# A change to a kernel

A Trainium2 kernel in raw Bass. Each change is traced through the code before it is run; then its result is given, and at the end why.

## The inputs

From the reference program:

~~~python
D_MODEL = 1024
BATCH = 1
SEQ = 128
DEPTH = 2
DEC_BATCH = 1
DEC_SEQ = 256
PAST_LEN = 128
GRID_W = 64
Q_BLOCK = 128
ROPE_THETA = 10000.0
RMS_EPS = 1e-6
LN_EPS = 1e-5
CONV_CH = D_MODEL // 2
CONV_WIDTH = 31
CONV_PAD = CONV_WIDTH // 2
HEAD_DIM = 64
GQA_HEADS = (D_MODEL // 2) // HEAD_DIM
GQA_KV_HEADS = 2
GQA_GROUP = GQA_HEADS // GQA_KV_HEADS
EVEN_SPLITS = [2 * CONV_CH, 2 * CONV_CH + GQA_HEADS * HEAD_DIM, 2 * CONV_CH + (GQA_HEADS + GQA_KV_HEADS) * HEAD_DIM]
EVEN_IN = 2 * CONV_CH + (GQA_HEADS + 2 * GQA_KV_HEADS) * HEAD_DIM
EVEN_OUT = CONV_CH + GQA_HEADS * HEAD_DIM
DIFF_HD = 64
DIFF_HEADS = (D_MODEL // 2) // (2 * DIFF_HD)
DIFF_W = DIFF_HEADS * 2 * DIFF_HD
LAMBDA_INIT = 0.8 - 0.6 * math.exp(-0.3 * 1)
MLA_HEADS = 8
MLA_NOPE = 64
MLA_ROPE = 32
MLA_QK = MLA_NOPE + MLA_ROPE
MLA_V = 64
MLA_Q_RANK = 256
MLA_KV_RANK = 128
ODD_SPLITS = [DIFF_W, 2 * DIFF_W, 3 * DIFF_W, 3 * DIFF_W + MLA_Q_RANK, 3 * DIFF_W + MLA_Q_RANK + MLA_KV_RANK]
~~~

The reference program's inputs, by name, type and shape:

~~~text
x_prompt: float32 [1, 128, 1024]
x_sample: float32 [1, 256, 1024]
cache_l0_gqa_k: float32 [1, 128, 2, 64]
cache_l0_gqa_v: float32 [1, 128, 2, 64]
cache_l1_diff_k: float32 [1, 128, 4, 2, 64]
cache_l1_diff_v: float32 [1, 128, 4, 128]
cache_l1_mla_ckv: float32 [1, 128, 128]
cache_l1_mla_krope: float32 [1, 128, 32]
c: float32 [1, 1024]
c_ctx: float32 [1024]
l0_ada_w: float32 [1024, 6144]
l0_ada_b: float32 [6144]
l0_norm1_g: float32 [1024]
l0_norm2_g: float32 [1024]
l0_w_in: float32 [1024, 1792]
l0_conv_dw_w: float32 [31, 512]
l0_conv_dw_b: float32 [512]
l0_conv_ln_g: float32 [512]
l0_conv_ln_b: float32 [512]
l0_q_norm_g: float32 [64]
l0_k_norm_g: float32 [64]
l0_w_out: float32 [1024, 1024]
l0_ffn_w1: float32 [1024, 2816]
l0_ffn_w3: float32 [1024, 2816]
l0_ffn_w2: float32 [2816, 1024]
l1_ada_w: float32 [1024, 6144]
l1_ada_b: float32 [6144]
l1_norm1_g: float32 [1024]
l1_norm2_g: float32 [1024]
l1_w_in: float32 [1024, 1952]
l1_diff_q_norm_g: float32 [64]
l1_diff_k_norm_g: float32 [64]
l1_lambda_q1: float32 [64]
l1_lambda_k1: float32 [64]
l1_lambda_q2: float32 [64]
l1_lambda_k2: float32 [64]
l1_diff_subln_g: float32 [128]
l1_mla_q_a_norm_g: float32 [256]
l1_mla_w_qb: float32 [256, 768]
l1_mla_kv_a_norm_g: float32 [128]
l1_mla_w_kvb: float32 [128, 1024]
l1_mla_q_norm_g: float32 [96]
l1_mla_k_norm_g: float32 [96]
l1_w_out: float32 [1024, 1024]
l1_router_w: float32 [1024, 8]
l1_moe_w1: float32 [8, 1024, 1408]
l1_moe_w3: float32 [8, 1024, 1408]
l1_moe_w2: float32 [8, 1408, 1024]
~~~

## The kernel

This version passes the check below. Parts that the changes do not touch are left out, as marked.

~~~python
import math
from contextlib import ExitStack
import numpy as np
import concourse.bass as bass
from concourse import mybir
F32 = mybir.dt.float32
F32R = mybir.dt.float32r
U32 = mybir.dt.uint32
ACT = mybir.ActivationFunctionType
ALU = mybir.AluOpType
AX = mybir.AxisListType
P = 128
D = 1024
KD = D // P
NT = 3
TOK = NT * P
NC = 512
CT = NC // P
CW = 31
PAD = CW // 2
CSEG = [(PAD, 0, P), (3 * PAD + P, P, 2 * P)]
CLEN = 4 * PAD + TOK
COUT = CLEN - 2 * PAD
HD = 64
DIFF_W = 512
MLA_H, NOPE, ROPE, VD, QR, KVR = 8, 64, 32, 64, 256, 128
QK = NOPE + ROPE
LAMBDA_INIT = 0.8 - 0.6 * math.exp(-0.3 * 1)
NE = 8
FE = 1408
FT = FE // P
FC = 4
FN = FE // FC
YC = 4
YN = D // YC
RMS_EPS = 1e-6
LN_EPS = 1e-5
R = 2
S = 2
SLOT = KD * FN
assert SLOT == FT * YN
AHEAD = S - 1
C_ID, C_LN = 0, 128
C_COS, C_SIN = 256, 384
C_COSR, C_SINR = 512, 576
C_SEL, C_SELB = 640, 642
C_IOTA, C_EPS = 898, 906
C_END = 908
def constants():
# ... lines 50 to 54 left out
    col = np.tile(np.arange(64), n // 64).astype(np.float32)
# ... lines 56 to 66 left out
    c[[0, 1, 4], C_SELB:C_SELB + P] = 1.0
    c[[2, 3, 4], C_SELB + P:C_SELB + 2 * P] = 1.0
    c[:, C_IOTA:C_IOTA + NE] = np.arange(NE)
    c[:, C_EPS] = RMS_EPS
    c[:, C_EPS + 1] = LN_EPS
    return c
def trunk_step(nc, A, out):
    ctx = ExitStack()
    with ctx:
        def sb(name, shape, dt=F32):
            return ctx.enter_context(nc.sbuf_tensor(name, shape, dt))
        def sem(name):
            return ctx.enter_context(nc.semaphore(name))
        x = sb("x", [P, NT, D])
        hTh = sb("hTh", [P, KD, TOK], F32R)
        hTl = sb("hTl", [P, KD, TOK], F32R)
        work = sb("work", [P, NT * FE])
        raw = sb("raw", [P, R, SLOT])
        Wh = sb("Wh", [P, S, SLOT], F32R)
        Wl = sb("Wl", [P, S, SLOT], F32R)
        gate_b = sb("gate_b", [P, 2, 2, D])
        cst = sb("cst", [P, C_END])
        hf = sb("hf", [P, 2, TOK])
        scr = sb("scr", [P, 1024])
        csil = sb("csil", [P, 2 * KD])
        chl = sb("chl", [P, KD, P], F32R)
# ... lines 93 to 97 left out
        comb = sb("comb", [P, NT, NE])
        comb_e = sb("comb_e", [P, NT])
        mx8 = sb("mx8", [P, NT, 8])
        ix8 = sb("ix8", [P, NT, 8], U32)
        ix8f = sb("ix8f", [P, NT, 8])
        rt = sb("rt", [P, 64])
        marks = sb("marks", [P, 64])
        cckv = sb("cckv", [P, KVR])
        ckr = sb("ckr", [P, ROPE])
        def phase(*specs):
            with ExitStack() as own:
                return [own.enter_context(nc.sbuf_tensor(n, s, d)) for n, s, d in specs]
        stage, stage_w = phase(("stage", [P, P], F32), ("stage_w", [P, P], F32))
# ... lines 111 to 113 left out
            ("qT0", [P, 4, TOK], F32), ("kT0", [P, 4 * P], F32), ("PT0", [P, 2, TOK], F32),
            ("ck0", [P, P], F32), ("cv0", [P, P], F32))
        gTh, gTl = phase(("gTh", [P, FT, TOK], F32R), ("gTl", [P, FT, TOK], F32R))
        zd, qT1, kT1, PT1, cdk, cdv = phase(
            ("zd", [P, NT, 3 * DIFF_W], F32), ("qT1", [P, 4, TOK], F32), ("kT1", [P, 4, 4 * P], F32),
            ("PT1", [P, 2, TOK], F32), ("cdk", [P, DIFF_W], F32), ("cdv", [P, DIFF_W], F32))
        kv, kT2, qT2, PT2 = phase(
            ("kv", [P, 4, 1024], F32), ("kT2", [P, 8, 4 * P], F32), ("qT2", [P, 8, TOK], F32),
            ("PT2", [P, 2, TOK], F32))
        xn = work[:, 0:NT * D].rearrange("p (t n) -> p t n", t=NT)
        gt = work[:, :].rearrange("p (t n) -> p t n", t=NT)
        zm = work[:, 0:NT * 416].rearrange("p (t n) -> p t n", t=NT)
        ktmp = work[:, 1248:2784].rearrange("p (b n) -> p b n", b=2)
        osb = work[:, 1248:1760]
        od = work[:, 1760:2016]
# ... lines 129 to 132 left out
        ident = cst[:, C_ID:C_ID + P]
# ... lines 134 to 136 left out
        G = {}
        at = 0
# ... lines 139 to 145 left out
        V_N = {(0, 0): 16, (0, 1): 24, (1, 0): 32, (1, 1): 40}
        V_DWB, V_LNG, V_LNB = 48, 52, 56
        psA = [ctx.enter_context(nc.psum_tensor(f"psA{i}", [P, 512], F32)) for i in range(3)]
        psB = [ctx.enter_context(nc.psum_tensor(f"psB{i}", [P, 512], F32)) for i in range(3)]
        psT = [ctx.enter_context(nc.psum_tensor(f"psT{i}", [P, 512], F32)) for i in range(2)]
# ... lines 151 to 153 left out
        def unit(kt, n, *pieces):
            units.append((pieces, kt, n))
        base = {}
        for l in range(2):
# ... lines 158 to 180 left out
            for j in range(YC):
                unit(KD, YN, (0, w_out[:, :, j * YN:(j + 1) * YN]))
            if l == 1:
                base["router"] = len(units)
                unit(KD, NE, (0, rows(A["l1_router_w"])))
            base["ffn", l] = len(units)
            for i in range(2 if l == 0 else NE):
                for j in range(3 * FC):
                    unit(KD if j < 2 * FC else FT, FN if j < 2 * FC else YN, (0, None))
        n_units = len(units)
        ffn_w = [
            (A["l0_ffn_w1"].rearrange("(k p) (e n) -> e p k n", p=P, e=2),
             A["l0_ffn_w3"].rearrange("(k p) (e n) -> e p k n", p=P, e=2),
# ... lines 194 to 198 left out
        landed, count = [], [0] * R
        for u, (pieces, _, _) in enumerate(units):
            count[u % R] += 16 * len(pieces)
            landed.append(count[u % R])
        def raw_of(u):
            _, kt, n = units[u]
            return raw[:, u % R, 0:kt * n]
        def hi_of(u):
            _, kt, n = units[u]
            return Wh[:, u % S, 0:kt * n]
        def lo_of(u):
            _, kt, n = units[u]
            return Wl[:, u % S, 0:kt * n]
        def by_k(view, u):
            return view.rearrange("p (k n) -> p k n", k=units[u][1])
        first = {}
        groups = {"A": 0, "B": 0, "T": 0}
        def takes(name, a=0, b=0, t=0):
            first[name] = dict(groups)
            groups["A"] += a
            groups["B"] += b
            groups["T"] += t
        takes("setup", t=2)
        for l in range(2):
# ... lines 223 to 236 left out
                takes("prep2", t=14)
                takes("attend2", a=24, b=3, t=24 + NT)
            takes(("out", l), b=NT * YC)
            takes(("norm", l, 1), t=KD)
            if l == 1:
                takes("router", b=NT)
            k = 2 if l == 0 else NE
            takes(("ffn", l), a=12 * k, b=24 * k, t=FT * k)
        raw_landed = [sem(f"raw_landed{i}") for i in range(R)]
        hi_ready = sem("hi_ready")
        lo_ready = sem("lo_ready")
        psA_full, psA_free = sem("psA_full"), sem("psA_free")
        psB_full, psB_free = sem("psB_full"), sem("psB_free")
        psT_full, psT_free = sem("psT_full"), sem("psT_free")
# ... lines 251 to 273 left out
        x_added = sem("x_added")
# ... lines 275 to 277 left out
        comb_ready = sem("comb_ready")
        logit_e = sem("logit_e")
        router_in = sem("router_in")
        lam_in = sem("lam_in")
        lam_e = sem("lam_e")
        gT_hi = sem("gT_hi")
        conv_chain = sem("conv_chain")
        def wait(eng, s, v):
            if not isinstance(v, int) or v > 0:
                eng.wait_ge(s, v)
        H, at = {}, 0
        for name, n in (("norm0", KD), ("att0", NT), ("conv", CT), ("norm1", KD), ("norm2", KD),
                        ("att1", NT), ("latT", 3), ("att2", NT), ("norm3", KD)):
            H[name] = at
            at += n
        last_group = {}
        for l in range(2):
            for u in range(24):
                last_group[base["ada", l] + u] = ("B", first["ada", l]["B"] + u)
            for j in range(YC):
                last_group[base["out", l] + j] = ("B", first["out", l]["B"] + NT * j + NT - 1)
            f = first["ffn", l]
            for i in range(2 if l == 0 else NE):
                for j in range(3 * FC):
                    if j < 2 * FC and j % 2 == 0:
                        g = ("A", f["A"] + 12 * i + NT * (j // 2) + NT - 1)
                    elif j < 2 * FC:
                        g = ("B", f["B"] + 24 * i + NT * (j // 2) + NT - 1)
                    else:
# ... lines 307 to 319 left out
        TGROUPS = {2: (0, 1), 4: (2, 3, 4), 6: (5, 6, 7), 8: (8, 9, 10)}
# ... lines 321 to 323 left out
            return first[f"attend{a}"]["T"] + s + sum(otile_at(t) <= s for t in range(NT - 1))
        def otgroup(a, t):
            f = first[f"attend{a}"]["T"]
            return f + otile_at(t) + t if t < NT - 1 else f + 8 * NT + NT - 1
        def ckvT(h):
            return h[:, 6:8, :].rearrange("p a b -> p (a b)")[:, 0:4 * P]
        def yv(c):
            return cpad[:, c, 0:TOK]
        qm = work[:, 1248:3552].rearrange("p (t n) -> p t n", t=NT)
        SS, RT, RC = 96, 112, 128
        def keys_of(t):
            return [0] if t == 0 else [1, 2, 3]
        def key_cols(t):
            return (0, P) if t == 0 else (P, 4 * P)
        def head0(s):
# ... lines 339 to 356 left out
        ATT = [
# ... lines 358 to 361 left out
        NS = 8 * NT
# ... lines 363 to 369 left out
        def _(sp):
            def load(u, i=0, j=0, view=None):
                _, kt, n = units[u + j]
                wait(sp, lo_ready, u + j + 12 * i - R + 1)
                dst = by_k(raw_of(u + j), u + j)
                if view is not None:
                    sp.dma_start(dst, view).then_inc(raw_landed[(u + j) % R], 16)
                    return
                pieces = units[u + j][0]
                for c, src in pieces:
                    sp.dma_start(dst[:, :, c:c + n // len(pieces)], src).then_inc(raw_landed[(u + j) % R], 16)
            def load_ffn(l, i):
                w1, w3, w2 = ffn_w[l]
                for j in range(3 * FC):
                    if j < 2 * FC:
                        c = j // 2
                        view = (w1, w3)[j % 2][i, :, :, c * FN:(c + 1) * FN]
                    else:
                        c = j - 2 * FC
                        view = w2[i, :, :, c * YN:(c + 1) * YN]
                    load(base["ffn", l], i, j, view)
            sp.dma_start(stage[0:KD, :], A["c_ctx"].rearrange("(k p) -> k p", p=P)).then_inc(const_in, 16)
            sp.dma_start(stage[KD:2 * KD, :], A["c"].rearrange("b (k p) -> (b k) p", p=P)).then_inc(const_in, 16)
            sp.dma_start(cst[:, :], A["consts"]).then_inc(const_in, 16)
            for (l, w), r in V_N.items():
                sp.dma_start(stage[r:r + KD, :],
                             A[f"l{l}_norm{w + 1}_g"].rearrange("(k p) -> k p", p=P)).then_inc(const_in, 16)
            for name, r in (("l0_conv_dw_b", V_DWB), ("l0_conv_ln_g", V_LNG), ("l0_conv_ln_b", V_LNB)):
                sp.dma_start(stage[r:r + CT, :], A[name].rearrange("(k p) -> k p", p=P)).then_inc(const_in, 16)
            sp.dma_start(stage_w[0:CW * CT, :],
                         A["l0_conv_dw_w"].rearrange("w (k p) -> (w k) p", p=P)).then_inc(const_in, 16)
            for l in range(2):
                for u in range(base["ada", l], base["ffn", l]):
                    load(u)
                with sp.Fori(0, 2 if l == 0 else NE) as i:
                    load_ffn(l, i)
            sp.wait_ge(x_added, 12 * (2 + 2 + NE))
            sp.dma_start(out[0][0], x[:, 0, :]).then_inc(y_out, 16)
            sp.dma_start(out[1][0].rearrange("(t p) n -> p t n", p=P), x[:, 1:NT, :]).then_inc(y_out, 16)
            sp.wait_ge(y_out, 32)
            sp.wait_ge(state_out, 16 * 6)
        @block.gpsimd
        def _(pool):
            pool.dma_start(x[:, 0, :], A["x_prompt"][0]).then_inc(x_in, 16)
            pool.dma_start(x[:, 1:NT, :], A["x_sample"][0].rearrange("(t p) n -> p t n", p=P)).then_inc(x_in, 16)
            for name, view in G.items():
                pool.dma_start(view, A[name].partition_broadcast(P)).then_inc(gains_in, 16)
            pool.dma_start(cckv[:, :], A["cache_l1_mla_ckv"][0]).then_inc(cache_in, 16)
            pool.dma_start(ckr[:, :], A["cache_l1_mla_krope"][0]).then_inc(cache_in, 16)
            def bias_row(l):
                wait(pool, psB_free, first["ada", l]["B"])
                pool.wait_ge(psT_full, first["ada", l]["T"])
                pool.dma_start(mrow[4:5, :], A[f"l{l}_ada_b"].rearrange("(a n) -> a n", a=1)).then_inc(bias_in, 16)
            def mods_done(l):
                pool.wait_ge(psB_free, first["mods", l]["B"] + 8)
                pool.wait_ge(psT_free, first["mods", l]["T"] + 1)
            def add(b, i=0):
                for j in range(YC):
                    for t in range(NT):
                        pool.wait_ge(psB_free, b + j * NT + t + 1 + 24 * i)
                        dst = x[:, t, j * YN:(j + 1) * YN]
                        pool.tensor_tensor(dst, dst, ytmp[:, t, :], ALU.add).then_inc(x_added, 1)
            bias_row(0)
            mods_done(0)
            pool.dma_start(ck0[:, :], A["cache_l0_gqa_k"].rearrange("b s h d -> (b s) (h d)")).then_inc(cache_in, 16)
            pool.dma_start(cv0[:, :], A["cache_l0_gqa_v"].rearrange("b s h d -> (b s) (h d)")).then_inc(cache_in, 16)
            pool.memset(cpad[:, :, :], 0.0).then_inc(pool_chain, 1)
            pool.wait_ge(z_ready, 1)
            pool.dma_start(out[2].rearrange("b s h d -> (b s) (h d)"), zq[:, 0, 512:640]).then_inc(state_out, 16)
            pool.dma_start(out[3].rearrange("b s h d -> (b s) (h d)"), zq[:, 0, 640:768]).then_inc(state_out, 16)
            add(first["out", 0]["B"])
            with pool.Fori(0, 2) as i:
                add(first["ffn", 0]["B"] + 12, i)
            bias_row(1)
            mods_done(1)
            pool.dma_start(cdk[:, :], A["cache_l1_diff_k"].rearrange("b s h j d -> (b s) (h j d)")).then_inc(cache_in, 16)
            pool.dma_start(cdv[:, :], A["cache_l1_diff_v"].rearrange("b s h d -> (b s) (h d)")).then_inc(cache_in, 16)
            pool.wait_ge(state_out, 32)
            pool.wait_ge(z_ready, 4)
            pool.dma_start(out[4].rearrange("b s h j d -> (b s) (h j d)"), zd[:, 0, 512:1024]).then_inc(state_out, 16)
            pool.dma_start(out[5].rearrange("b s h d -> (b s) (h d)"), zd[:, 0, 1024:1536]).then_inc(state_out, 16)
            pool.wait_ge(state_out, 64)
            pool.wait_ge(z_ready, 7)
            pool.dma_start(out[6][0], zm[:, 0, QR:QR + KVR]).then_inc(state_out, 16)
            pool.dma_start(out[7][0], zm[:, 0, QR + KVR:416]).then_inc(state_out, 16)
            add(first["out", 1]["B"])
            with pool.Fori(0, NE) as i:
                add(first["ffn", 1]["B"] + 12, i)
        @block.scalar
        def _(act):
            chain = [0]
            def link(ins):
                chain[0] += 1
                ins.then_inc(act_chain, 1)
                act.wait_ge(act_chain, chain[0])
            def split_hi(u, i=0, per=12):
# ... lines 466 to 470 left out
                elif not isinstance(i, int):
                    act.wait_ge(psB_full, last_group[u - S + per][1] + 1 + per * (i - 1))
                act.copy(hi_of(u), raw_of(u)).then_inc(hi_ready, 1)
            def step(u):
                if u + AHEAD < n_units:
# ... lines 476 to 526 left out
            def ffn(l):
                u0, f, k = base["ffn", l], first["ffn", l], (2 if l == 0 else NE)
                act.wait_ge(state_out, 32)
                with act.Fori(0, k) as i:
                    for j in range(3 * FC):
                        if j + AHEAD < 3 * FC:
                            split_hi(u0 + j + AHEAD, i)
                        elif l == 0:
                            split_hi(u0 + j + AHEAD, i)
                        else:
                            with act.If(i < k - 1):
                                split_hi(u0 + j + AHEAD, i)
                        if j < 2 * FC and j % 2 == 0:
                            for t in range(NT):
                                g = f["A"] + NT * (j // 2) + t
                                act.wait_ge(psA_full, g + 1 + 12 * i)
                                act.activation(gt[:, t, j // 2 * FN:(j // 2 + 1) * FN], psA[g % 3][:, 0:FN],
                                               ACT.Silu).then_inc(psA_free, 1)
                        for q in TGROUPS.get(j, ()):
                            act.wait_ge(psT_full, f["T"] + q + 1 + FT * i)
                            act.copy(gTh[:, q, :], psT[q % 2][:, 0:TOK]).then_inc(gT_hi, 1)
# ... lines 548 to 591 left out
            for q in range(3):
                k = first["latT"]["T"] + q
                act.wait_ge(psT_full, k + 1)
                dst = hTh[:, 4 + q, :] if q < 2 else ckvT(hTh)
                act.copy(dst, psT[k % 2][:, 0:TOK if q < 2 else 4 * P]).then_inc(hT_hi, 1)
            for j in range(4):
                step(base["lat", 1] + j)
# ... lines 599 to 601 left out
            for j in range(YC):
                step(base["out", 1] + j)
            norm()
            step(base["router"])
            act.wait_ge(router_in, 1)
            act.activation(rt[:, 4:7], rt[:, 0:3], ACT.Exp).then_inc(logit_e, 1)
            ffn(1)
        @block.tensor
        def _(pe):
            def free_a(g, i=0, per=12):
                if g >= 3:
                    pe.wait_ge(psA_free, g - 2 + per * i)
            def free_b(g, i=0, per=24):
                if g >= 3:
                    pe.wait_ge(psB_free, g - 2 + per * i)
            def free_t(g):
                if g >= 2:
                    pe.wait_ge(psT_free, g - 1)
            def split_products(o, pairs):
                n = len(pairs)
# ... lines 622 to 848 left out
            for n in range(14):
# ... lines 850 to 852 left out
                for j in range(4):
                    h = n % 2 * 4 + j
                    src = qm[:, t, h * QK:(h + 1) * QK] if n < 6 else ktmp[:, t % 2, h * QK:(h + 1) * QK]
                    last = pe.transpose(psT[(g0 + n) % 2][0:QK, j * P:(j + 1) * P], src, ident)
                last.then_inc(psT_full, 1)
            pe.wait_ge(psT_free, g0 + 14)
            attend(2)
            out_projection(1)
            norm(1, 1)
            pe.wait_ge(hT_lo, H["norm3"] + KD)
            unit_b(base["router"], first["router"]["B"], (hTh, hTl))
            ffn(1)
        @block.vector
        def _(dve):
            chain = [0]
            def link(ins):
                chain[0] += 1
                ins.then_inc(dve_chain, 1)
                dve.wait_ge(dve_chain, chain[0])
            def split_lo(u, i=0, per=12):
                dve.wait_ge(hi_ready, u + 1 + per * i)
                dve.tensor_tensor(lo_of(u), raw_of(u), hi_of(u).bitcast(F32), ALU.subtract).then_inc(lo_ready, 1)
            def step(u):
                if u + AHEAD < n_units:
# ... lines 877 to 1295 left out
            g = first["router"]["B"]
            dve.wait_ge(psB_full, g + NT)
            for t in range(NT):
                b = psB[(g + t) % 3][:, 0:NE]
                link(dve.max(mx8[:, t, :], b))
                dve.max_index(ix8[:, t, :], mx8[:, t, :], b).then_inc(psB_free, 1)
            dve.wait_ge(psB_free, g + NT)
            link(dve.tensor_copy(ix8f[:, :, :], ix8[:, :, :]))
            dve.tensor_tensor(rt[:, 0:3], mx8[:, :, 1], mx8[:, :, 0], ALU.subtract).then_inc(router_in, 1)
            dve.wait_ge(logit_e, 1)
            link(dve.tensor_scalar(rt[:, 8:11], rt[:, 4:7], 1.0, None, ALU.add))
            link(dve.reciprocal(rt[:, 12:15], rt[:, 8:11]))
            link(dve.tensor_tensor(rt[:, 16:19], rt[:, 12:15], rt[:, 4:7], ALU.mult))
            iota = cst[:, C_IOTA:C_IOTA + NE]
            for t in range(NT):
                link(dve.tensor_scalar(rt[:, 24:32], iota, ix8f[:, t, 0:1], rt[:, 12 + t:13 + t],
                                       ALU.is_equal, ALU.mult))
                link(dve.tensor_scalar(rt[:, 32:40], iota, ix8f[:, t, 1:2], rt[:, 16 + t:17 + t],
                                       ALU.is_equal, ALU.mult))
                link(dve.tensor_tensor(comb[:, t, :], rt[:, 24:32], rt[:, 32:40], ALU.add))
            ffn(1, 48, 2 * FT)
_OUTS = [(1, P, D), (1, 2 * P, D), (1, P, 2, HD), (1, P, 2, HD), (1, P, 4, 2, HD), (1, P, 4, 2 * HD),
         (1, P, KVR), (1, P, ROPE)]
def kernel(**inputs):
    import concourse.bacc as _bacc
    from concourse.bass_utils import run_bass_kernel_spmd as _run
    nc = _bacc.Bacc("TRN2", target_bir_lowering=False, num_devices=1)
    arrays = {f"in_{n}": np.ascontiguousarray(a) for n, a in inputs.items()}
    arrays["in_consts"] = constants()
    A = {n[3:]: nc.dram_tensor(n, a.shape, mybir.dt.from_np(a.dtype), kind="ExternalInput").ap()
         for n, a in arrays.items()}
    out = [nc.dram_tensor(f"out_{i}", s, F32, kind="ExternalOutput").ap() for i, s in enumerate(_OUTS)]
    trunk_step(nc, A, out)
    r = _run(nc, [arrays], core_ids=[0])
    return tuple(r.results[0][f"out_{i}"] for i in range(len(_OUTS)))
~~~

## The check

Each version is built for the chip and then run in the instruction-level simulator with its race detector on. The run must end, and the outputs must be finite and agree with the reference within bounds. A version can fail by a data race, a semaphore race, a deadlock, NaN or inf, wrong values, a read of memory that it has not written, or a refusal by the build. The simulator fills memory that was never written with NaN and refuses most reads of bytes that still belong to an earlier tile. The race detector takes semaphore waits and drains, with what follows from them, as order. Queue order serves between TensorE's matmuls and transposes, except in the row-tile case below; on another engine it does not order a compute instruction's write after an earlier compute instruction's read, whatever the distance. It also counts as data races, when nothing orders them, two engines on one PSUM bank and 32-partition quadrant, reads included; two matmuls from different row tiles of one tiling mode into one bank and quadrant; and two Pool instructions in which different Q7 cores both read or both write the same 16 partitions, the cores being counted from each operand's start partition. A wait on an engine's compute instruction covers its earlier compute instructions. Most reads of SBUF or PSUM bytes last written under another tensor's name are refused, padding included.

## Change 1, to the kernel above

~~~diff
--- before.py
+++ after.py
@@ -6,6 +6,7 @@
 F32 = mybir.dt.float32
 F32R = mybir.dt.float32r
 U32 = mybir.dt.uint32
+I32 = mybir.dt.int32
 ACT = mybir.ActivationFunctionType
 ALU = mybir.AluOpType
 AX = mybir.AxisListType
@@ -37,9 +38,18 @@
 LN_EPS = 1e-5
 R = 2
 S = 2
-SLOT = KD * FN
-assert SLOT == FT * YN
+SLOT = 3072
+assert SLOT >= KD * FN == FT * YN
 AHEAD = S - 1
+HALVES = 6 * FC
+HSLOTS = 4
+HSLOT = R * SLOT // HSLOTS
+HALF_K = [(0, 4), (4, 8)], [(0, 6), (6, 11)]
+EXTRA = 5
+JOB_A, JOB_B, JOB_T = 8, 20, 6
+W2_AT = (4, 5, 9, 13)
+ADD_AT = (6, 10, 14, 17)
+assert HSLOT >= 6 * YN and HALVES % HSLOTS == 0
 C_ID, C_LN = 0, 128
 C_COS, C_SIN = 256, 384
 C_COSR, C_SINR = 512, 576
@@ -70,6 +80,9 @@
     c[:, C_EPS] = RMS_EPS
     c[:, C_EPS + 1] = LN_EPS
     return c
+def job_constants():
+    return np.concatenate([np.triu(np.ones((P, P))), np.ones((P, P)),
+                           np.tile(np.arange(P), (P, 1))], axis=1).astype(np.float32)
 def trunk_step(nc, A, out):
     ctx = ExitStack()
     with ctx:
@@ -81,9 +94,9 @@
         hTh = sb("hTh", [P, KD, TOK], F32R)
         hTl = sb("hTl", [P, KD, TOK], F32R)
         work = sb("work", [P, NT * FE])
-        raw = sb("raw", [P, R, SLOT])
-        Wh = sb("Wh", [P, S, SLOT], F32R)
-        Wl = sb("Wl", [P, S, SLOT], F32R)
+        raw = sb("raw", [P, R * SLOT])
+        Wh = sb("Wh", [P, S * SLOT], F32R)
+        Wl = sb("Wl", [P, S * SLOT], F32R)
         gate_b = sb("gate_b", [P, 2, 2, D])
         cst = sb("cst", [P, C_END])
         hf = sb("hf", [P, 2, TOK])
@@ -101,6 +114,11 @@
         ix8 = sb("ix8", [P, NT, 8], U32)
         ix8f = sb("ix8f", [P, NT, 8])
         rt = sb("rt", [P, 64])
+        mask = sb("mask", [P, NT, NE])
+        slot = sb("slot", [P, NT, NE + 1])
+        slot_e = sb("slot_e", [P, NT])
+        jobs = sb("jobs", [P, 112])
+        jobs_i = sb("jobs_i", [P, 8], I32)
         marks = sb("marks", [P, 64])
         cckv = sb("cckv", [P, KVR])
         ckr = sb("ckr", [P, ROPE])
@@ -117,9 +135,13 @@
         zd, qT1, kT1, PT1, cdk, cdv = phase(
             ("zd", [P, NT, 3 * DIFF_W], F32), ("qT1", [P, 4, TOK], F32), ("kT1", [P, 4, 4 * P], F32),
             ("PT1", [P, 2, TOK], F32), ("cdk", [P, DIFF_W], F32), ("cdv", [P, DIFF_W], F32))
-        kv, kT2, qT2, PT2 = phase(
-            ("kv", [P, 4, 1024], F32), ("kT2", [P, 8, 4 * P], F32), ("qT2", [P, 8, TOK], F32),
-            ("PT2", [P, 2, TOK], F32))
+        kv, kT2, qT2 = phase(
+            ("kv", [P, 4, 1024], F32), ("kT2", [P, 8, 4 * P], F32), ("qT2", [P, 8, TOK], F32))
+        PT2 = hf
+        toks_h, toks_l, mTh, mTl, yh, yl, pick, pickT, jcst = phase(
+            ("toks_h", [P, NT, D], F32R), ("toks_l", [P, NT, D], F32R), ("mTh", [P, FT, P], F32R),
+            ("mTl", [P, FT, P], F32R), ("yh", [P, 2, YN], F32R), ("yl", [P, 2, YN], F32R),
+            ("pick", [P, NT, P], F32R), ("pickT", [P, TOK], F32R), ("jcst", [P, 3 * P], F32))
         xn = work[:, 0:NT * D].rearrange("p (t n) -> p t n", t=NT)
         gt = work[:, :].rearrange("p (t n) -> p t n", t=NT)
         zm = work[:, 0:NT * 416].rearrange("p (t n) -> p t n", t=NT)
@@ -184,7 +206,7 @@
                 base["router"] = len(units)
                 unit(KD, NE, (0, rows(A["l1_router_w"])))
             base["ffn", l] = len(units)
-            for i in range(2 if l == 0 else NE):
+            for i in range(2 if l == 0 else 0):
                 for j in range(3 * FC):
                     unit(KD if j < 2 * FC else FT, FN if j < 2 * FC else YN, (0, None))
         n_units = len(units)
@@ -202,13 +224,16 @@
             landed.append(count[u % R])
         def raw_of(u):
             _, kt, n = units[u]
-            return raw[:, u % R, 0:kt * n]
+            at = u % R * SLOT
+            return raw[:, at:at + kt * n]
         def hi_of(u):
             _, kt, n = units[u]
-            return Wh[:, u % S, 0:kt * n]
+            at = u % S * SLOT
+            return Wh[:, at:at + kt * n]
         def lo_of(u):
             _, kt, n = units[u]
-            return Wl[:, u % S, 0:kt * n]
+            at = u % S * SLOT
+            return Wl[:, at:at + kt * n]
         def by_k(view, u):
             return view.rearrange("p (k n) -> p k n", k=units[u][1])
         first = {}
@@ -240,8 +265,12 @@
             takes(("norm", l, 1), t=KD)
             if l == 1:
                 takes("router", b=NT)
-            k = 2 if l == 0 else NE
-            takes(("ffn", l), a=12 * k, b=24 * k, t=FT * k)
+            if l == 0:
+                takes(("ffn", l), a=12 * 2, b=24 * 2, t=FT * 2)
+            else:
+                takes("tables", b=1)
+                takes("tokens", a=2 * NT, b=2 * NT)
+                takes("jobs")
         raw_landed = [sem(f"raw_landed{i}") for i in range(R)]
         hi_ready = sem("hi_ready")
         lo_ready = sem("lo_ready")
@@ -282,6 +311,17 @@
         lam_e = sem("lam_e")
         gT_hi = sem("gT_hi")
         conv_chain = sem("conv_chain")
+        half_landed = [sem(f"half_landed{i}") for i in range(HSLOTS)]
+        half_hi = sem("half_hi")
+        half_lo = sem("half_lo")
+        half_used = sem("half_used")
+        mask_ready = sem("mask_ready")
+        table_ready = sem("table_ready")
+        jcst_in = sem("jcst_in")
+        place_ready = sem("place_ready")
+        pick_ready = sem("pick_ready")
+        pick_part = sem("pick_part")
+        y_hi = sem("y_hi")
         def wait(eng, s, v):
             if not isinstance(v, int) or v > 0:
                 eng.wait_ge(s, v)
@@ -296,8 +336,8 @@
                 last_group[base["ada", l] + u] = ("B", first["ada", l]["B"] + u)
             for j in range(YC):
                 last_group[base["out", l] + j] = ("B", first["out", l]["B"] + NT * j + NT - 1)
-            f = first["ffn", l]
-            for i in range(2 if l == 0 else NE):
+            for i in range(2 if l == 0 else 0):
+                f = first["ffn", l]
                 for j in range(3 * FC):
                     if j < 2 * FC and j % 2 == 0:
                         g = ("A", f["A"] + 12 * i + NT * (j // 2) + NT - 1)
@@ -329,6 +369,38 @@
             return h[:, 6:8, :].rearrange("p a b -> p (a b)")[:, 0:4 * P]
         def yv(c):
             return cpad[:, c, 0:TOK]
+        def half_shape(h):
+            (k0, k1), n = HALF_K[h >= 4 * FC][h % 2], (FN if h < 4 * FC else YN)
+            return k0, k1, n
+        def half_of(t, h):
+            k0, k1, n = half_shape(h)
+            at = h % HSLOTS * HSLOT
+            return t[:, at:at + (k1 - k0) * n]
+        def used_signal(h, n):
+            j = h // 2
+            if h % 2 == 0:
+                return half_used, 3 * FC * n + j + 1
+            if j >= 2 * FC:
+                return psB_full, first["jobs"]["B"] + W2_AT[j - 2 * FC] + 1 + JOB_B * n
+            if j % 2:
+                return psB_full, first["jobs"]["B"] + j // 2 + 1 + JOB_B * n
+            return psA_full, first["jobs"]["A"] + FC + j // 2 + 1 + JOB_A * n
+        JT = {2: ((1, (0,)), (2, (1,))), 4: ((3, (2, 3, 4)),), 6: ((4, (5, 6, 7)),), 8: ((5, (8, 9, 10)),)}
+        psAj, psBj = psA[0:2], psB + psA[2:3]
+        ytj = scr[:, 0:4 * YN].rearrange("p (b n) -> p b n", b=4)
+        picked = [h[:, :, 0:P] for h in (hTh, hTl)]
+        gj = work[:, 0:FE]
+        def over_jobs(eng, body):
+            with eng.Fori(0, NE) as i:
+                body(i, True)
+            return further_jobs(eng, body)
+        def further_jobs(eng, body):
+            eng.wait_ge(table_ready, 1)
+            more = eng.value_load(jobs_i[0:1, 0:1], min_val=0, max_val=EXTRA)
+            with eng.Fori(0, EXTRA) as i:
+                with eng.If(i < more):
+                    body(i, False)
+            return more
         qm = work[:, 1248:3552].rearrange("p (t n) -> p t n", t=NT)
         SS, RT, RC = 96, 112, 128
         def keys_of(t):
@@ -398,12 +470,41 @@
                 sp.dma_start(stage[r:r + CT, :], A[name].rearrange("(k p) -> k p", p=P)).then_inc(const_in, 16)
             sp.dma_start(stage_w[0:CW * CT, :],
                          A["l0_conv_dw_w"].rearrange("w (k p) -> (w k) p", p=P)).then_inc(const_in, 16)
-            for l in range(2):
-                for u in range(base["ada", l], base["ffn", l]):
-                    load(u)
-                with sp.Fori(0, 2 if l == 0 else NE) as i:
-                    load_ffn(l, i)
-            sp.wait_ge(x_added, 12 * (2 + 2 + NE))
+            def load_half(e, h, n, wait_for=None):
+                k0, k1, cols = half_shape(h)
+                j = h // 2
+                w1, w3, w2 = ffn_w[1]
+                c = (j // 2 if j < 2 * FC else j - 2 * FC) * cols
+                view = (w2 if j >= 2 * FC else (w1, w3)[j % 2])[e, :, k0:k1, c:c + cols]
+                if wait_for is None:
+                    sp.wait_ge(half_lo, h + 1 - HSLOTS + HALVES * n)
+                sp.dma_start(half_of(raw, h).rearrange("p (k n) -> p k n", k=k1 - k0),
+                             view).then_inc(half_landed[h % HSLOTS], 16)
+            for u in range(base["ada", 0], base["ffn", 0]):
+                load(u)
+            with sp.Fori(0, 2) as i:
+                load_ffn(0, i)
+            for u in range(base["ada", 1], n_units):
+                load(u)
+            sp.wait_ge(lo_ready, n_units)
+            for h in range(HSLOTS):
+                load_half(0, h, 0, "split")
+            def job(i, one_each):
+                if one_each:
+                    for h in range(HSLOTS, HALVES):
+                        load_half(i, h, i)
+                    for h in range(HSLOTS):
+                        load_half(i + 1, h, i + 1)
+                else:
+                    e = sp.value_load(jobs_i[0:1, bass.ds(i + 1, 1)], min_val=0, max_val=NE - 1)
+                    for h in range(HALVES):
+                        load_half(e, h, i + NE)
+            with sp.Fori(0, NE - 1) as i:
+                job(i, True)
+            for h in range(HSLOTS, HALVES):
+                load_half(NE - 1, h, NE - 1)
+            more = further_jobs(sp, job)
+            sp.wait_ge(x_added, 12 * (2 + 2 + NE) + 12 * more)
             sp.dma_start(out[0][0], x[:, 0, :]).then_inc(y_out, 16)
             sp.dma_start(out[1][0].rearrange("(t p) n -> p t n", p=P), x[:, 1:NT, :]).then_inc(y_out, 16)
             sp.wait_ge(y_out, 32)
@@ -453,8 +554,16 @@
             pool.dma_start(out[6][0], zm[:, 0, QR:QR + KVR]).then_inc(state_out, 16)
             pool.dma_start(out[7][0], zm[:, 0, QR + KVR:416]).then_inc(state_out, 16)
             add(first["out", 1]["B"])
-            with pool.Fori(0, NE) as i:
-                add(first["ffn", 1]["B"] + 12, i)
+            pool.dma_start(jcst[:, :], A["job_consts"]).then_inc(jcst_in, 16)
+            def job(i, one_each):
+                n = i if one_each else i + NE
+                for c in range(YC):
+                    for t in range(NT):
+                        b = first["jobs"]["B"] + ADD_AT[c] + t
+                        pool.wait_ge(psB_free, b + 1 + JOB_B * n)
+                        dst = x[:, t, c * YN:(c + 1) * YN]
+                        pool.tensor_tensor(dst, dst, ytj[:, (NT * c + t) % 4, :], ALU.add).then_inc(x_added, 1)
+            over_jobs(pool, job)
         @block.scalar
         def _(act):
             chain = [0]
@@ -605,7 +714,64 @@
             step(base["router"])
             act.wait_ge(router_in, 1)
             act.activation(rt[:, 4:7], rt[:, 0:3], ACT.Exp).then_inc(logit_e, 1)
-            ffn(1)
+            for q in range(2 * NT):
+                g = first["tokens"]["A"] + q
+                act.wait_ge(psA_full, g + 1)
+                act.copy(toks_h[:, q // 2, q % 2 * 512:(q % 2 + 1) * 512], psA[g % 3][:, :]).then_inc(psA_free, 1)
+            def split_half(h, n):
+                k0, k1, cols = half_shape(h)
+                act.wait_ge(half_landed[h % HSLOTS], 16 * (h // HSLOTS + 1) + 16 * (HALVES // HSLOTS) * n)
+                act.copy(half_of(Wh, h), half_of(raw, h)).then_inc(half_hi, 1)
+            def gathered(n):
+                for q in range(4):
+                    act.wait_ge(psA_full, first["jobs"]["A"] + q + 1 + JOB_A * n)
+                    act.copy(picked[q // 2][:, q % 2 * 4:q % 2 * 4 + 4, :],
+                             psAj[q % 2][:, :].rearrange("p (f n) -> p f n", f=4)).then_inc(psA_free, 1)
+            def job(i, one_each):
+                n = i if one_each else i + NE
+                f = first["jobs"]
+                if not one_each:
+                    act.wait_ge(psB_full, f["B"] + JOB_B * n)
+                    for h in range(HSLOTS - 1):
+                        split_half(h, n)
+                    gathered(n)
+                for h in range(HALVES):
+                    j = h // 2
+                    ahead = h + HSLOTS - 1
+                    if ahead < HALVES:
+                        act.wait_ge(*used_signal(h - 1, n) if h else used_signal(HALVES - 1, n - 1))
+                        split_half(ahead, n)
+                    elif one_each:
+                        with act.If(i < NE - 1):
+                            act.wait_ge(*used_signal(h - 1, n))
+                            split_half(ahead - HALVES, n + 1)
+                    if h == 4 * FC:
+                        transposed(j, n)
+                        if one_each:
+                            with act.If(i < NE - 1):
+                                gathered(n + 1)
+                    if h % 2 == 0:
+                        continue
+                    if j < 2 * FC and j % 2 == 0:
+                        g = FC + j // 2
+                        act.wait_ge(psA_full, f["A"] + g + 1 + JOB_A * n)
+                        act.activation(gj[:, j // 2 * FN:(j // 2 + 1) * FN], psAj[g % 2][:, 0:FN],
+                                       ACT.Silu).then_inc(psA_free, 1)
+                        transposed(j, n)
+                    elif j >= 2 * FC:
+                        c = j - 2 * FC
+                        act.wait_ge(psB_full, f["B"] + W2_AT[c] + 1 + JOB_B * n)
+                        act.copy(yh[:, c % 2, :], psBj[W2_AT[c] % 4][:, 0:YN]).then_inc(y_hi, 1)
+            def transposed(j, n):
+                for g, tiles in JT.get(j, ()):
+                    act.wait_ge(psT_full, first["jobs"]["T"] + g + 1 + JOB_T * n)
+                    act.copy(mTh[:, tiles[0]:tiles[-1] + 1, :],
+                             psT[g % 2][:, 0:P * len(tiles)].rearrange("p (f n) -> p f n", f=len(tiles))
+                             ).then_inc(gT_hi, 1)
+            for h in range(HSLOTS - 1):
+                split_half(h, 0)
+            gathered(0)
+            over_jobs(act, job)
         @block.tensor
         def _(pe):
             def free_a(g, i=0, per=12):
@@ -861,7 +1027,106 @@
             norm(1, 1)
             pe.wait_ge(hT_lo, H["norm3"] + KD)
             unit_b(base["router"], first["router"]["B"], (hTh, hTl))
-            ffn(1)
+            for part, banks, full_sem, free in ((hTh, psA, psA_full, free_a), (hTl, psB, psB_full, free_b)):
+                g0 = first["tokens"]["A" if part is hTh else "B"]
+                for q in range(2 * NT):
+                    if part is hTl and q == 0:
+                        g = first["tables"]["B"]
+                        pe.wait_ge(mask_ready, 1)
+                        pe.wait_ge(jcst_in, 16)
+                        free(g)
+                        for t in range(NT):
+                            for r in range(t + 1):
+                                pe.matmul(psB[g % 3][:, t * NE:(t + 1) * NE], jcst[:, P:2 * P] if r < t else
+                                          jcst[:, 0:P], mask[:, r, :], start=(r == 0), stop=(r == t))
+                        for t in range(NT):
+                            last = pe.matmul(psB[g % 3][:, NT * NE:(NT + 1) * NE], jcst[:, P:2 * P], mask[:, t, :],
+                                             start=(t == 0), stop=(t == NT - 1))
+                        last.then_inc(psB_full, 1)
+                    g = g0 + q
+                    free(g)
+                    for k in range(4):
+                        last = pe.transpose(banks[g % 3][:, k * P:(k + 1) * P],
+                                            part[:, q % 2 * 4 + k, q // 2 * P:(q // 2 + 1) * P].bitcast(F32), ident)
+                    last.then_inc(full_sem, 1)
+            f = first["jobs"]
+            pe.wait_ge(psA_free, f["A"])
+            pe.wait_ge(psB_free, f["B"])
+            pe.wait_ge(psT_free, f["T"])
+            def gather(n):
+                pe.wait_ge(pick_ready, n + 1)
+                for q in range(4):
+                    pe.wait_ge(psA_free, f["A"] + q - 1 + JOB_A * n)
+                    src = (toks_h, toks_l)[q // 2]
+                    for k in range(4):
+                        c = (q % 2 * 4 + k) * P
+                        for t in range(NT):
+                            last = pe.matmul(psAj[q % 2][:, k * P:(k + 1) * P], src[:, t, c:c + P], pick[:, t, :],
+                                             start=(t == 0), stop=(t == NT - 1))
+                    last.then_inc(psA_full, 1)
+            def turn(j, n):
+                pe.wait_ge(psB_free, f["B"] + j // 2 + JOB_B * n)
+                for g, tiles in JT.get(j, ()):
+                    pe.wait_ge(psT_free, f["T"] + g - 1 + JOB_T * n)
+                    for k, q in enumerate(tiles):
+                        last = pe.transpose(psT[g % 2][:, k * P:(k + 1) * P], gj[:, q * P:(q + 1) * P], ident)
+                    last.then_inc(psT_full, 1)
+            def half_products(h, n, bank, free_sem, free_at, full_sem, stat):
+                k0, k1, cols = half_shape(h)
+                wh, wl = (half_of(w, h).rearrange("p (k n) -> p k n", k=k1 - k0) for w in (Wh, Wl))
+                pe.wait_ge(half_lo, h + 1 + HALVES * n)
+                if h % 2 == 0:
+                    pe.wait_ge(free_sem, free_at)
+                o = bank[:, 0:cols]
+                for k in range(k0, k1):
+                    pe.matmul(o, stat[0][:, k, :], wh[:, k - k0, :], start=(k == 0), stop=False)
+                    pe.matmul(o, stat[0][:, k, :], wl[:, k - k0, :], start=False, stop=False)
+                    last = pe.matmul(o, stat[1][:, k, :], wh[:, k - k0, :], start=False,
+                                     stop=(h % 2 == 1 and k == k1 - 1))
+                last.then_inc(full_sem if h % 2 else half_used, 1)
+            def give_back(c, n):
+                pe.wait_ge(psB_free, f["B"] + W2_AT[c] + 1 + JOB_B * n)
+                for t in range(NT):
+                    b = ADD_AT[c] + t
+                    pe.wait_ge(psB_free, f["B"] + b - 3 + JOB_B * n)
+                    o, at = psBj[b % 4][:, 0:YN], pickT[:, t * P:(t + 1) * P]
+                    pe.matmul(o, at, yh[:, c % 2, :], start=True, stop=False)
+                    pe.matmul(o, at, yl[:, c % 2, :], start=False, stop=True).then_inc(psB_full, 1)
+            def job(i, one_each):
+                n = i if one_each else i + NE
+                if not one_each:
+                    gather(n)
+                pe.wait_ge(psA_free, f["A"] + FC + JOB_A * n)
+                for h in range(HALVES):
+                    j = h // 2
+                    if j >= 2 * FC:
+                        if h <= 4 * FC + 1:
+                            pe.wait_ge(psT_free, f["T"] + JOB_T - 1 + h - 4 * FC + JOB_T * n)
+                        b = W2_AT[j - 2 * FC]
+                        half_products(h, n, psBj[b % 4], psB_free, f["B"] + b - 3 + JOB_B * n, psB_full, (mTh, mTl))
+                    elif j % 2:
+                        b = j // 2
+                        half_products(h, n, psBj[b % 4], psB_free, f["B"] + b - 3 + JOB_B * n, psB_full, picked)
+                    else:
+                        a = FC + j // 2
+                        half_products(h, n, psAj[a % 2], psA_free, f["A"] + a - 1 + JOB_A * n, psA_full, picked)
+                    if h == 1:
+                        pe.wait_ge(psT_free, f["T"] - 1 + JOB_T * n)
+                        for t in range(NT):
+                            last = pe.transpose(psT[0][:, t * P:(t + 1) * P], pick[:, t, :].bitcast(F32), ident)
+                        last.then_inc(psT_full, 1)
+                    if h % 2 and j < 2 * FC and j in JT:
+                        turn(j, n)
+                    if h == 4 * FC:
+                        turn(j, n)
+                        if one_each:
+                            with pe.If(i < NE - 1):
+                                gather(n + 1)
+                    if h % 2 and j > 2 * FC:
+                        give_back(j - 2 * FC - 1, n)
+                give_back(YC - 1, n)
+            gather(0)
+            over_jobs(pe, job)
         @block.vector
         def _(dve):
             chain = [0]
@@ -1308,12 +1573,130 @@
             link(dve.tensor_tensor(rt[:, 16:19], rt[:, 12:15], rt[:, 4:7], ALU.mult))
             iota = cst[:, C_IOTA:C_IOTA + NE]
             for t in range(NT):
-                link(dve.tensor_scalar(rt[:, 24:32], iota, ix8f[:, t, 0:1], rt[:, 12 + t:13 + t],
-                                       ALU.is_equal, ALU.mult))
+                link(dve.tensor_scalar(rt[:, 40:48], iota, ix8f[:, t, 0:1], None, ALU.is_equal))
+                link(dve.scalar_tensor_tensor(out=mask[:, t, :], in0=iota, scalar=ix8f[:, t, 1:2], in1=rt[:, 40:48],
+                                              op0=ALU.is_equal, op1=ALU.add))
+                link(dve.tensor_scalar(rt[:, 24:32], rt[:, 40:48], rt[:, 12 + t:13 + t], None, ALU.mult))
                 link(dve.tensor_scalar(rt[:, 32:40], iota, ix8f[:, t, 1:2], rt[:, 16 + t:17 + t],
                                        ALU.is_equal, ALU.mult))
                 link(dve.tensor_tensor(comb[:, t, :], rt[:, 24:32], rt[:, 32:40], ALU.add))
-            ffn(1, 48, 2 * FT)
+            nothing().then_inc(mask_ready, 1)
+            g = first["tables"]["B"]
+            dve.wait_ge(psB_full, g + 1)
+            all_places = slot[:, :, 0:NE]
+            link(dve.tensor_tensor(all_places, psB[g % 3][:, 0:NT * NE].rearrange("p (t e) -> p t e", t=NT),
+                                   mask[:, :, :], ALU.mult))
+            link(dve.tensor_scalar(all_places, all_places, -1.0, None, ALU.add))
+            dve.tensor_copy(jobs[:, 0:NE], psB[g % 3][:, NT * NE:(NT + 1) * NE]).then_inc(psB_free, 1)
+            dve.wait_ge(psB_free, g + 1)
+            link(dve.tensor_scalar(jobs[:, 8:16], jobs[:, 0:8], P + 0.5, None, ALU.is_gt))
+            link(dve.scalar_tensor_tensor(out=jobs[:, 16:24], in0=jobs[:, 0:8], scalar=2 * P + 0.5,
+                                          in1=jobs[:, 8:16], op0=ALU.is_gt, op1=ALU.add))
+            for e in range(1, NE):
+                link(dve.tensor_tensor(jobs[:, 16 + e:17 + e], jobs[:, 15 + e:16 + e], jobs[:, 16 + e:17 + e],
+                                       ALU.add))
+            run = jobs[:, 16:24].unsqueeze(1).to_broadcast([P, EXTRA, NE])
+            below = jobs[:, 24:24 + EXTRA * NE].rearrange("p (j e) -> p j e", j=EXTRA)
+            link(dve.tensor_tensor(below, run, iota[:, 0:EXTRA].unsqueeze(2).to_broadcast([P, EXTRA, NE]),
+                                   ALU.is_le))
+            link(dve.tensor_copy(jobs[:, 64:65], jobs[:, 23:24]))
+            link(dve.tensor_reduce(jobs[:, 65:65 + EXTRA], below, AX.X, ALU.add))
+            link(dve.tensor_scalar(jobs[:, 65:65 + EXTRA], jobs[:, 65:65 + EXTRA], NE - 1.0, None, ALU.min))
+            link(dve.tensor_tensor(below, below, run, ALU.mult))
+            link(dve.tensor_reduce(jobs[:, 72:72 + EXTRA], below, AX.X, ALU.max))
+            link(dve.tensor_tensor(jobs[:, 80:80 + EXTRA], iota[:, 0:EXTRA], jobs[:, 72:72 + EXTRA], ALU.subtract))
+            link(dve.tensor_scalar(jobs[:, 88:88 + EXTRA], jobs[:, 80:80 + EXTRA], float(P), float(P),
+                                   ALU.mult, ALU.add))
+            dve.tensor_copy(jobs_i[:, 0:1 + EXTRA], jobs[:, 64:65 + EXTRA]).then_inc(table_ready, 1)
+            for q in range(2 * NT):
+                g = first["tokens"]["B"] + q
+                dve.wait_ge(psB_full, g + 1)
+                dve.tensor_copy(toks_l[:, q // 2, q % 2 * 512:(q % 2 + 1) * 512], psB[g % 3][:, :]).then_inc(psB_free, 1)
+            f = first["jobs"]
+            def choose(e, n, start):
+                if isinstance(e, int):
+                    src = slot[:, :, e]
+                else:
+                    src = slot[:, :, bass.ds(e, 1)].rearrange("p t e -> p (t e)")
+                dve.tensor_scalar(slot_e[:, :], src, start, None, ALU.subtract).then_inc(place_ready, 1)
+                dve.wait_ge(place_ready, n + 1)
+                for t in range(NT):
+                    ins = dve.tensor_scalar(pick[:, t, :], jcst[:, 2 * P:3 * P], slot_e[:, t:t + 1], None,
+                                            ALU.is_equal)
+                    ins.then_inc(pick_part if t < NT - 1 else pick_ready, 1)
+            def split_half(h, n):
+                dve.wait_ge(half_hi, h + 1 + HALVES * n)
+                dve.tensor_tensor(half_of(Wl, h), half_of(raw, h), half_of(Wh, h).bitcast(F32),
+                                  ALU.subtract).then_inc(half_lo, 1)
+            def turned(j, n):
+                for g, tiles in JT.get(j, ()):
+                    k = len(tiles)
+                    dve.wait_ge(gT_hi, 2 * FT + g + (JOB_T - 1) * n)
+                    c = slice(tiles[0], tiles[-1] + 1)
+                    dve.tensor_tensor(mTl[:, c, :], psT[g % 2][:, 0:P * k].rearrange("p (f n) -> p f n", f=k),
+                                      mTh[:, c, :].bitcast(F32), ALU.subtract).then_inc(psT_free, 1)
+            def given_back(c, n):
+                for t in range(NT):
+                    b = ADD_AT[c] + t
+                    dve.wait_ge(x_added, 48 + NT * c + t - 3 + 12 * n)
+                    dve.wait_ge(psB_full, f["B"] + b + 1 + JOB_B * n)
+                    dve.scalar_tensor_tensor(out=ytj[:, (NT * c + t) % 4, :], in0=psBj[b % 4][:, 0:YN],
+                                             scalar=comb_e[:, t:t + 1],
+                                             in1=gate_b[:, 1, 0 if t == 0 else 1, c * YN:(c + 1) * YN],
+                                             op0=ALU.mult, op1=ALU.mult).then_inc(psB_free, 1)
+            def job(i, one_each):
+                n = i if one_each else i + NE
+                if one_each:
+                    e = i
+                else:
+                    e = dve.value_load(jobs_i[0:1, bass.ds(i + 1, 1)], min_val=0, max_val=NE - 1)
+                    for h in range(HSLOTS - 1):
+                        split_half(h, n)
+                    choose(e, n, jobs[:, bass.ds(i + 88, 1)])
+                dve.wait_ge(psB_free, f["B"] + JOB_B * n)
+                dve.tensor_copy(comb_e[:, :], comb[:, :, bass.ds(e, 1)].rearrange("p t e -> p (t e)")
+                                ).then_inc(comb_ready, 1)
+                dve.wait_ge(comb_ready, n + 1)
+                for h in range(HALVES):
+                    j = h // 2
+                    ahead = h + HSLOTS - 1
+                    if ahead < HALVES:
+                        split_half(ahead, n)
+                    elif one_each:
+                        with dve.If(i < NE - 1):
+                            split_half(ahead - HALVES, n + 1)
+                    if h == 1:
+                        dve.wait_ge(psT_full, f["T"] + 1 + JOB_T * n)
+                        dve.tensor_copy(pickT[:, :], psT[0][:, 0:TOK]).then_inc(psT_free, 1)
+                    if h == 8 and one_each:
+                        with dve.If(i < NE - 1):
+                            dve.wait_ge(pick_ready, n + 1)
+                            choose(i + 1, n + 1, 0.0)
+                    if h == 4 * FC:
+                        turned(j, n)
+                    if h % 2 == 0:
+                        continue
+                    if j < 2 * FC and j % 2:
+                        c = j // 2
+                        dve.wait_ge(psA_free, f["A"] + FC + c + 1 + JOB_A * n)
+                        dve.wait_ge(psB_full, f["B"] + c + 1 + JOB_B * n)
+                        dst = gj[:, c * FN:(c + 1) * FN]
+                        dve.tensor_tensor(dst, dst, psBj[c % 4][:, 0:FN], ALU.mult).then_inc(psB_free, 1)
+                    elif j < 2 * FC:
+                        turned(j, n)
+                    else:
+                        c = j - 2 * FC
+                        dve.wait_ge(y_hi, c + 1 + YC * n)
+                        dve.tensor_tensor(yl[:, c % 2, :], psBj[W2_AT[c] % 4][:, 0:YN], yh[:, c % 2, :].bitcast(F32),
+                                          ALU.subtract).then_inc(psB_free, 1)
+                        if c > 0:
+                            given_back(c - 1, n)
+                given_back(YC - 1, n)
+            for h in range(HSLOTS - 1):
+                split_half(h, 0)
+            dve.wait_ge(jcst_in, 16)
+            choose(0, 0, 0.0)
+            over_jobs(dve, job)
 _OUTS = [(1, P, D), (1, 2 * P, D), (1, P, 2, HD), (1, P, 2, HD), (1, P, 4, 2, HD), (1, P, 4, 2 * HD),
          (1, P, KVR), (1, P, ROPE)]
 def kernel(**inputs):
@@ -1322,6 +1705,7 @@
     nc = _bacc.Bacc("TRN2", target_bir_lowering=False, num_devices=1)
     arrays = {f"in_{n}": np.ascontiguousarray(a) for n, a in inputs.items()}
     arrays["in_consts"] = constants()
+    arrays["in_job_consts"] = job_constants()
     A = {n[3:]: nc.dram_tensor(n, a.shape, mybir.dt.from_np(a.dtype), kind="ExternalInput").ap()
          for n, a in arrays.items()}
     out = [nc.dram_tensor(f"out_{i}", s, F32, kind="ExternalOutput").ap() for i, s in enumerate(_OUTS)]
~~~

### Trace

1. Hunks in order.
- Constants: `SLOT` 2816 to 3072 elements, `HSLOT` = 1536, 24 halves per job, job counts A 8, B 20, T 6.
- `job_constants`: triangle, ones and iota, 384 columns.
- `raw`, `Wh`, `Wl` become flat; `mask`, `slot`, `slot_e`, `jobs`, `jobs_i` are new.
- `PT2` becomes `hf`; a new phase holds `toks_h/l`, `mTh/l`, `yh/yl`, `pick`, `pickT`, `jcst`.
- Layer 1 FFN units go; groups "tables", "tokens", "jobs" and eleven semaphore names arrive.
- Helpers: halves, `psBj` (four banks, with `psA[2]`), `ytj` in `scr`, `picked` in `hTh/hTl`, `gj` in `work`.
- sp, pool, act, pe and dve: `ffn(1)` becomes eight jobs plus up to five under `If`.

2. Is there space? Raw, Wh and Wl grow 3*2*256*4 = 6144 B. The kv phase shrinks from 48128 to 45056 B; the new phase is 12288*2+5632*2+2048*2+1536*3 = 44544 B. Small tensors add about 700 B, so growth is about 3.8 KiB. Lines 93 to 97 and 111 to 113 are left out, so no total can be formed; nothing printed shows an overflow.

3. Are half slots reused safely? Load h of job n waits `half_lo` >= h-3+24n, the count after half h-4, which had the same slot h%4. For h=0 of job 1 this is 21, half 20 of job 0. The first four loads follow `lo_ready` at `n_units`. `half_landed` expects 16*(h//4+1)+96n, six loads per slot per job; a slot's next load follows its reader, so increments do not mix.

4. Can act overwrite `Wh` still being read? Half h+3 goes to slot (h-1)%4 after `used_signal(h-1, n)`. Even halves count `half_used` at 12n+j+1; odd ones use the bank's full signal: half 1 psA group 4, half 3 psB group 0, half 17 psB group 4, half 23 psB group 13. At h=0, `used_signal(23, n-1)` is f.B+14+20(n-1). At h=21 the next job's half 0 waits for half 20. DVE writes `Wl` after `half_hi`, so it inherits that order. The first splits follow the token groups' psA_full, later on PE than the router unit.

5. Do psB numbers match issue order? PE issues w3 0 to 3, then 4, 5, adds 6-8, 9, adds 10-12, 13, adds 14-16, 17-19: twenty. Each waits `b - 3`, meaning group b-4 is free, with bank b%4; 20%4 = 0. DVE frees in the same order: yl for c=1, then `given_back(0)`. Act reads a W2 bank first and DVE waits `y_hi` c+1+4n before reading it, so they do not collide.

6. psA: gather takes 0-3, w1 takes 4-7, banks alternating with `q-1` and `a-1`. `psA_free` >= f.A+4+8n precedes products, so `picked` is whole. Act writes `picked` for n+1 after gather(n+1), which PE issues after half 16, beyond the last reader, half 15.

7. psT: pickT is group 0, the turns 1 to 5. Group 0 waits 6n-1, previous group 4, same bank. `gT_hi` starts at 22 and gains five per job, matching `2 * FT + g + 5n`. Turn j=2 needs columns below 256 of 352; j=4, 640 of 704; j=6, 1024 of 1056; j=8 all 1408. Half 16 uses tiles 0-5 and waits groups 0-4; half 17 waits group 5.

8. Could the jobs deadlock? At h=5 act splits half 8 after half 4, runs Silu, then awaits the turn. PE's turn awaits product 0, done by DVE at h=3; DVE then splits half 8, already raised, and turns. At h=16 PE's turn needs product 3 from DVE h=15; `gather(n+1)` needs `pick_ready` from DVE h=8. At h=21 DVE's split of next half 0 needs act's, issued before act's yh copy; that needs raw loaded after `half_lo` of half 20, done at DVE h=17. No cycle.

9. `pick` and `slot_e`. `choose(i+1)` follows `pick_ready` n+1 and DVE's wait on psT_full group 0, so both PE readers, gather and transpose, are past. An extra job lacks the explicit `pick_ready` wait. Is `slot_e` then raced? PE's gather(7) waited for pick 7, and DVE later waited on PE's groups, so order follows. The ninth column of `slot` keeps the index i+1=8 in range and is never read. `pickT` is complete for PE through psT_free >= f.T+1 in turn g=2.

10. Extra jobs. `jobs[16:24]` holds 0, 1 or 2 extras, summed along experts. With `run` 0,1,1,3,..., job 1 counts three experts with run <= 1, giving expert 3; the maximum before is 1, so start is (1-1)*128+128 = 128. With 768 assignments over at most 384 each, five extras is the maximum (129*5 = 645, 257*2+129 = 643; six need 771 or more). All engines load the same count after `table_ready`, and the final wait adds 12*more.

11. Table values. `jcst[:, 0:P]` is upper triangular, so its transpose product is an inclusive count; earlier tiles use ones. Groups in one bank run one after another, so a later start clears bits of finished sums only, as the Trainium skill describes for zero regions. Place minus one gives -1 for the unrouted, which matches no iota.

12. `ytj`: use m=3c+t waits 45+m+12n, with 48 adds before: slot m-4 is released. The last out-projection adds precede the norm that reads x, though `norm` is left out. `yh[0]` for c=2 is rewritten after group 9, issued after `give_back(0)`.

13. Aliased bytes. The new phase is written after PE's attention: act after token groups, and `jcst` after `add` waited on out-projection psB_free. Each name is written before its first read: `toks` by both copies before f.A and f.B are free, `jcst` under `jcst_in`. `hf` as `PT2` lies between two norms; `attend`, `low` and `norm` are left out, so its order cannot be fully read.

14. Operands: selection matmuls pair F32R with F32R, the tables F32 with F32; one PSUM input per DVE instruction; Pool touches SBUF only. The removed `state_out` 32 wait is implied, since the layer 0 FFN retains it.

15. No printed line yields a fault. The riskiest new access is act's reuse of `Wh` by halves, closed by `act.wait_ge(*used_signal(h - 1, n) if h else ...)`. Remaining doubt is the space total and `hf` shared in hidden code. The forecast is a pass.

Verdict before the run: it passes the check (chance of passing: 82 in 100).

### Result

The version passed the check.

## Why change 1 passed

A near version failed with a data race:

~~~text
RaceCondition: Single-core race (core 0)
READ(mTh) without proper synchronization with prior op WRITE(mTh) which is Activation instruction #350, but this READ is only synchronized with Activation instructions through #348.
Prior Instruction I-1994 : ACT TensorCopy wait:S[psT_full]>=R[Activation_tmp_1991] out=[dt.float32r@mTh_set+640:[[1408, 128], [1, 384]]] in=[dt.float32@psT0_set:[[512, 128], [1, 384]]]  update:S[gT_hi]++1
[cut]
~~~

From that version to this one:

~~~diff
--- before.py
+++ after.py
@@ -739,9 +739,10 @@
                     j = h // 2
                     ahead = h + HSLOTS - 1
-                    act.wait_ge(*used_signal(h - 1, n) if h else used_signal(HALVES - 1, n - 1))
                     if ahead < HALVES:
+                        act.wait_ge(*used_signal(h - 1, n) if h else used_signal(HALVES - 1, n - 1))
                         split_half(ahead, n)
                     elif one_each:
                         with act.If(i < NE - 1):
+                            act.wait_ge(*used_signal(h - 1, n))
                             split_half(ahead - HALVES, n + 1)
                     if h == 4 * FC:
@@ -1100,6 +1101,6 @@
                     j = h // 2
                     if j >= 2 * FC:
-                        if h == 4 * FC + 1:
-                            pe.wait_ge(psT_free, f["T"] + JOB_T + JOB_T * n)
+                        if h <= 4 * FC + 1:
+                            pe.wait_ge(psT_free, f["T"] + JOB_T - 1 + h - 4 * FC + JOB_T * n)
                         b = W2_AT[j - 2 * FC]
                         half_products(h, n, psBj[b % 4], psB_free, f["B"] + b - 3 + JOB_B * n, psB_full, (mTh, mTl))
~~~

The easiest place to break is PE's first second-layer half. At h=16 the products read `mTh` and `mTl` tiles 0 to 5, and tile 5 comes from group 4, `(4, (5, 6, 7))`. Act copies that group to `mTh` in `transposed`, and DVE then writes `mTl` and raises `psT_free`. The line that keeps this right is `pe.wait_ge(psT_free, f["T"] + JOB_T - 1 + h - 4 * FC + JOB_T * n)` under `if h <= 4 * FC + 1`: the wait is f.T+5+6n at h=16 (groups 0 to 4) and f.T+6+6n at h=17 (group 5).

The near version waited only at h=17. Its message names the write at `mTh_set+640`, 384 wide, from `psT0`: 640 = 5*128, three tiles, bank 4%2 = 0, so group 4. The reader is half 16, since half 17 and the later halves follow the wait at h=17; its remaining waits reach too little: `half_lo` at 17+24n, which act's split of half 16 precedes, and that split is issued before the Silu and the group 4 copy. This fits "only synchronized with Activation instructions through #348" against #350. The preceding turn, j=6, asks only f.T+3+6n.

That PE's read needs a semaphore path to act's write comes from the message and the check. The same missing wait would expose `mTl`; not run.

On a chip. No chip run of this version is shown, and a pass in the simulator leaves that open.

The trace in hindsight. The forecast was right. The deciding step is 7: "Half 16 uses tiles 0-5 and waits groups 0-4; half 17 waits group 5", which is exactly what the near version lacked at half 16. The step did not quote the wait, and step 15 named the `Wh` reuse as the riskiest access instead. One figure is off: step 2's growth, 6144 - 3072 + about 700 B, is about 3.7 KiB and not 3.8, which decides nothing. The result settles, for the simulator, the doubts left open on the space total and on `hf` standing in for `PT2`, and it agrees with step 8's "No cycle". Steps 2, 12 and 13 rested partly on left-out lines: the tensors and phases in the omitted text, `norm`, and `attend` with `low` and `norm`.

To carry over. When a contraction is split into halves that start before all of its tiles are written, check for each half that its own wait counts the last tile group that half reads, as with tile 5 of `mTh` in half 16.
